# A change to a kernel

A Trainium2 kernel in raw Bass. Each change is traced through the code before it is run; then its result is given, and at the end why.

## The inputs

From the reference program:

~~~python
D_MODEL = 1024
BATCH = 1
SEQ = 512
DEPTH = 2
HEAD_DIM = 64
ROPE_THETA = 500000.0
ROT_DIMS = HEAD_DIM // 4
NORM_EPS = 1e-6
D_FF = 2816
Q_BLOCK = 128
MASK_BIG = 1e30
NSA_HEADS = 8
NSA_KV_GROUPS = 2
NSA_HPG = NSA_HEADS // NSA_KV_GROUPS
CMP_LEN = 32
CMP_STRIDE = 16
CMP_HIDDEN = 2 * HEAD_DIM
SEL_LEN = 64
SEL_TOPN = 16
SEL_LOCAL = 2
WIN_LEN = 512
DIL_HEADS = 8
DIL_PAIRS = ((128, 1), (512, 4), (2048, 16))
MLA_HEADS = 16
MLA_Q_RANK = 256
MLA_KV_RANK = 128
MLA_NOPE = 64
MLA_ROPE = 32
MLA_V = 64
NSA_Q_W = NSA_HEADS * HEAD_DIM
NSA_KV_W = NSA_KV_GROUPS * HEAD_DIM
NSA_GATE_W = 3 * NSA_HEADS
DIL_W = DIL_HEADS * HEAD_DIM
EVEN_IN_SPLITS = (NSA_Q_W,) + (NSA_KV_W,) * 6 + (NSA_GATE_W,) + (DIL_W,) * 3
EVEN_IN_W = sum(EVEN_IN_SPLITS)
EVEN_OUT_W = NSA_Q_W + DIL_W
MLA_IN_W = MLA_Q_RANK + MLA_KV_RANK + MLA_ROPE
N_EVEN = (DEPTH + 1) // 2
N_ODD = DEPTH // 2
CTX_LEN = 256
GRID_W = 64
N_MIXERS = 3
MIXER_POOL = 0
MIXER_ATTN = 1
MIXER_RET = 2
ATTN_HEADS = 8
def setup_inputs(seed=0):
    out = dict(first_inputs(seed))
    for name, value in second_inputs(seed + 1).items():
        if name != "x":
            out[name + "_2"] = value
    return out
def setup_inputs(seed=0):
    import zlib
    import numpy as np
    out = dict(_drawn_inputs(seed))
    spreads = {}
    factors = {'ffn1_norm': 4.299,
     'ffn2_norm': 4.75,
     'mix_norm': 6.912,
     'nsa_cmp_pos_k': 8.0,
     'nsa_cmp_pos_v': 2.686,
     'mla_q_norm': 8.0,
     'mla_kv_norm': 8.0,
     'final_norm': 2.759,
     'ctx_2': 5.181,
     'ada_b_2': 3.743,
     'pool_b_2': 8.0,
     'pool_scale_2': 3.966,
     'attn_q_gain_2': 8.0,
     'attn_k_gain_2': 8.0,
     'ffn_conv_b_2': 32.722}
    for name, (base, spread) in spreads.items():
        noise = np.random.default_rng([zlib.crc32(name.encode()), seed]).standard_normal(out[name].shape)
        drawn = base * np.exp(spread * noise) if base else spread * noise
        out[name] = jnp.asarray(drawn.astype(out[name].dtype))
    for name, factor in factors.items():
        out[name] = (out[name] * factor).astype(out[name].dtype)
    return out
~~~

## The kernel

This version passes the check below. Parts that the changes do not touch are left out, as marked.

~~~python
from contextlib import ExitStack
import concourse.bass as bass
from concourse import mybir
import numpy as np
F32 = mybir.dt.float32
F32R = mybir.dt.float32r
ALU = mybir.AluOpType
ACT = mybir.ActivationFunctionType
AX = mybir.AxisListType
P = 128
D_MODEL = 1024
KT = D_MODEL // P
# ... lines 13 to 97 left out
        self.sem, self.planned = sem, 0
    def plan(self, n):
        first = self.planned
        self.planned += n
        return first
class Phase:
    def __init__(self, kind, first=0, n=0, half=0, norm=None, stream=None, mod=None, layer=None, wg=None, wu=None, wd=None,
                 xT=None, x_sig=None, T=None, xin=0, units=0, full=False, per_t=0, tab_in=0, work=None, mask=None, dim=0, heads=None,
                 later=(), ada=None):
        self.kind = kind
        self.first, self.n, self.half, self.norm, self.stream, self.mod, self.layer, self.wg = first, n, half, norm, stream, mod, layer, wg
# ... lines 109 to 115 stand in the diff
          "mla_w_ukv", "mla_w_out", "final_norm", "c_2", "ctx_2", "c_ctx_2", "ada_w_2", "ada_b_2", "norm_w_2",
          "pool_w_2", "pool_b_2", "pool_scale_2", "attn_w_qkv_2", "attn_q_gain_2", "attn_k_gain_2", "attn_w_o_2",
          "ffn_w_up_2", "ffn_conv_w_2", "ffn_conv_b_2", "ffn_w_down_2")
def build(nc, w, tables, out):
    ctx = ExitStack()
    with ctx:
# ... lines 122 to 134 left out
        a_hi = sb("a_hi", [P, KT, SEQ], F32R)
        a_lo = sb("a_lo", [P, KT, SEQ], F32R)
# ... lines 137 to 143 left out
        sq_sum = sb("sq_sum", [P, SEQ], F32)
        t1 = sb("t1", [P, SEQ], F32)
        t2 = sb("t2", [P, SEQ], F32)
# ... lines 147 to 150 left out
        mod = sb("mod", [P, 2, 2, 2, 8], F32)
# ... lines 152 to 251 left out
        ps = ctx.enter_context(nc.psum_tensor("ps", [P, 8, 512], F32))
# ... lines 253 to 265 left out
        x_done = sem("x_done")
        c_done = sem("c_done")
        a_hi_s = sem("a_hi_s")
        a_lo_s = sem("a_lo_s")
        sq_s = sem("sq_s")
        sum_s = sem("sum_s")
# ... lines 272 to 280 left out
        down_s = sem("down_s")
# ... lines 282 to 344 left out
        phases = []
# ... lines 346 to 353 left out
        def F_hi(f):
# ... lines 355 to 359 left out
                return F_last[:, :]
# ... lines 361 to 370 stand in the diff
            side.sq0, side.sum0, side.ss0 = c_sq_s.plan(KT), c_sum_s.plan(KT), c_ss_s.plan(1)
            side.root0, side.rstd0 = c_root_s.plan(1), c_rstd_s.plan(1)
            if mod is not None:
                side.unit0, side.aff0, side.hi0, side.lo0 = c_unit_s.plan(KT), c_aff_s.plan(KT), c_hi_s.plan(KT), c_lo_s.plan(KT)
            return side
        def pool_plan(tiles, v, sig, xT, T):
            st = Phase("pool_stage", mod=(0, 0, v), x_sig=sig, xT=xT, T=T)
            st.tiles = tiles
            st.unit0, st.pi0, st.po0, st.py0 = pool_unit_s.plan(KT), pi_s.plan(KT), po_s.plan(KT), py_s.plan(KT)
            st.hi0, st.lo0, st.step0 = pool_hi_s.plan(KT), pool_lo_s.plan(KT), pool_step.plan(4 + SUMS + KT)
# ... lines 381 to 387 stand in the diff
            ph.hid = hid_ctx if kind == "conv_ctx" else hid
# ... lines 389 to 395 stand in the diff
                ph.used0, ph.full0 = ada_used.plan(27), ada_full[0].plan(16 * 8)
                ph.turn0, ph.part0 = ada_turn.plan(3 * ph.ada[2]), ada_parts.plan(3 * ph.ada[2])
                ph.sum0_ada, ph.trc0 = ada_sum.plan(1), trc_s.plan(1)
            ph.d0 = down_s.plan(KT - 1)
            ph.x_sig.plan(KT)
            if kind in ("conv_ffn", "conv_ctx"):
                ph.cv0, ph.cx0 = conv_s.plan(2 * FT), cx_s.plan(2 * FT)
            bank_half[0] ^= 4
            return ph
        def vec(name, i=0, n=1):
            g, row, _ = VECTORS[name]
            return cols[:, g, row + i:row + i + n]
# ... lines 408 to 422 left out
        def out_plan(ph, hi, lo):
            ph.o_hi, ph.o_lo = hi, lo
            ph.tr0 = tr_s.plan(KT)
            ph.oh0, ph.ol0 = a_hi_s.plan(KT), a_lo_s.plan(KT)
            ph.d0 = down_s.plan(KT - 1)
            x_done.plan(KT)
            bank_half[0] ^= 4
# ... lines 430 to 436 stand in the diff
            ph.sg0, ph.cm0, ph.cd0, ph.ca0 = sg_s.plan(1), cm_s.plan(9), cd_s.plan(8), ca_s.plan(6)
# ... lines 438 to 467 left out
            out_plan(ph, a_hi, a_lo)
            return ph
# ... lines 470 to 476 stand in the diff
            ph.n2.rstd0, ph.n2.nrm0, ph.n2.ahi0, ph.n2.alo0 = rstd_s.plan(2), nrm_s.plan(3), a_hi_s.plan(3), a_lo_s.plan(3)
# ... lines 478 to 490 left out
        for l in range(2):
# ... lines 492 to 497 left out
            ffn_phase("ffn", w["ffn2_w_gate"][l], w["ffn2_w_up"][l], w["ffn2_w_down"][l],
                      norm=("ffn2_norm", 8 * l), ada=(l, 3, 2 - l), side=(None, ((0, 1, 1),))[l])
        phases[-1].pool_out = pooled
        def v_at(first, it, step):
            return first if it is None else it * step + first
        def attn_phase():
            ph = phase("attn", [CHUNK] * 16 + [CHUNK] * 8)
            ph.x_sig, ph.xin = x_done, x_done.planned
# ... lines 506 to 512 stand in the diff
            ph.rs0, ph.rc0, ph.nrm0, ph.ev0 = rs_s.plan(10), rc_s.plan(10), nrm_s.plan(10), ev_s.plan(4)
# ... lines 514 to 524 left out
            ph.first_splits = splits[0:4]
# ... lines 526 to 535 stand in the diff
        conv_c.xdone0 = x_done.planned
        xs = Phase("x_pool", xin=x_done.planned)
        xs.sq0, xs.sum0, xs.ss0, xs.root0, xs.rstd0 = sq_s.plan(2 * KT), sum_s.plan(2 * KT), ss_s.plan(2), root_s.plan(2), rstd_s.plan(2)
        x_done.plan(KT)
# ... lines 540 to 546 stand in the diff
        conv_c.after = conv_x
        attn_phase()
        conv_y = conv_phase(1, "x", 0)
        conv_y.nrm0, conv_y.aff0 = nrm_s.plan(KT), aff_s.plan(KT)
        ph = phase("store", [])
        ph.xin = x_done.planned
        ph.tv0, ph.vt0 = tv_s.plan(8), vt_s.plan(8)
        def attn_items():
# ... lines 555 to 576 left out
                items.append(group)
# ... lines 578 to 583 stand in the diff
            def load(dst, src, what):
                sp.dma_start(dst, src).then_inc(what.sem, 16)
                what.plan(16)
# ... lines 587 to 629 left out
            for ph in phases:
                b = ph.first
                if ph.kind == "conv_ctx":
                    wg = ph.wg.rearrange("(k p) f -> p k f", p=P)
                    wu = ph.wu.rearrange("(k p) f -> p k f", p=P)
# ... lines 635 to 642 left out
                elif ph.kind in ("ffn", "conv_ffn"):
                    wg = ph.wg.rearrange("(k p) f -> p k f", p=P)
                    wu = ph.wu.rearrange("(k p) f -> p k f", p=P)
# ... lines 646 to 743 left out
        def _(pe):
# ... lines 745 to 847 left out
            def project_out(ph, src, n0):
                half = ph.half
                for k in range(KT):
                    if k >= 4:
                        pe.wait_ge(a_lo_s.sem, ph.ol0 + k - 3)
# ... lines 853 to 861 left out
                for k in range(KT - 2):
                    w_ready(n0 + k)
                    pe.wait_ge(a_lo_s.sem, ph.ol0 + k + 1)
                    for m in range(KT):
                        if k == 0 and m == 4:
                            pe.wait_ge(a_lo_s.sem, ph.ol0 + KT)
# ... lines 868 to 877 left out
            def fold_ada(prev, bank, taken=True):
# ... lines 879 to 884 left out
                last.then_inc(ada_sum.sem, 1)
# ... lines 886 to 892 stand in the diff
                mm(ps[:, (ph.half + 7) % 8, 0:CTX], ones[:, :], spare(2), start=True, stop=True).then_inc(c_ss_s.sem, 1)
            def pool_product(st, n, m, dst):
                at = m // 2 % 2 * 512 + m % 2 * P
                for kt in range(2):
# ... lines 897 to 899 left out
                    last = three(dst, w_hi[:, n % SLOTS, cut], w_lo[:, n % SLOTS, cut], st.tiles.hi[:, src, :], st.tiles.lo[:, src, :],
                                 kt == 0, kt == 1)
                return last
            for ph in phases:
                b = ph.first
                if ph.kind == "even":
                    half = ph.half
                    for g in range(6):
# ... lines 908 to 911 left out
                        for j in range(4):
# ... lines 913 to 915 left out
                            for kk in range(2):
                                k = 2 * j + kk
                                if g == 0:
                                    pe.wait_ge(a_lo_s.sem, ph.al0 + k + 1)
                                for t in range(3 if g == 2 else 4):
                                    def cols_of(tensor):
                                        part = tensor[:, s, kk * W:(kk + 1) * W]
                                        at = 152 if (g, t) == (2, 2) else t * P
                                        return part[:, at:at + P]
                                    last = three(ps[:, bank0 + t, :], cols_of(w_hi), cols_of(w_lo), a_hi[:, k, :], a_lo[:, k, :],
                                                 k == 0, k == KT - 1)
                            last.then_inc(w_used.sem, 1)
                        if g == 0:
                            feature_sum(ph, SEQ)
                            fold_ada(ph.before, (half + 5) % 8)
# ... lines 931 to 999 left out
                elif ph.kind == "mla":
                    half = ph.half
                    for j in range(4):
                        n = b + j
                        w_ready(n)
                        for kk in range(2):
                            k = 2 * j + kk
                            pe.wait_ge(a_lo_s.sem, ph.al0 + k + 1)
                            for t in range(4):
                                at, width = ((0, P), (P, P), (2 * P, P), (320, 96))[t]
                                at += kk * 416
                                last = three(ps[0:width, half + t, :], w_hi[:, n % SLOTS, at:at + width],
                                             w_lo[:, n % SLOTS, at:at + width], a_hi[:, k, :], a_lo[:, k, :], k == 0, k == KT - 1)
                        last.then_inc(w_used.sem, 1)
                    feature_sum(ph, SEQ)
                    fold_ada(ph.before, (half + 5) % 8)
                    n2 = ph.n2
                    pe.wait_ge(root_s.sem, ph.root0 + 1)
                    pe.wait_ge(sum_s.sem, n2.sum0 + 2)
                    mm(ps[:, (half + 4) % 8, :], ones[:, :], sq_sum[:, :], start=True, stop=True).then_inc(ss_s.sem, 1)
                    pe.wait_ge(sum_s.sem, n2.sum0 + 3)
                    mm(ps[:, (half + 5) % 8, :], ones[:, :], sq_sum[:, :], start=True, stop=True).then_inc(ss_s.sem, 1)
# ... lines 1022 to 1025 left out
                    for h in range(16):
# ... lines 1027 to 1029 left out
                        pe.wait_ge(a_lo_s.sem, n2.alo0 + 2)
# ... lines 1031 to 1042 left out
                    pe.wait_ge(a_lo_s.sem, n2.alo0 + 3)
                    for h in range(16):
# ... lines 1045 to 1052 left out
                        if h % 8 == 7:
                            i0 = 4 * (h // 8)
# ... lines 1055 to 1090 left out
                elif ph.kind == "attn":
# ... lines 1092 to 1143 left out
                    for g in range(4):
                        T = CTX if g == 0 else SEQ
                        ready, ready0 = (c_lo_s, ph.ctx.lo0) if g == 0 else (a_lo_s, ph.lat.al0)
# ... lines 1147 to 1327 left out
        def split_lo(dve, n, it=None, step=0):
# ... lines 1329 to 1338 left out
            nc.vector.tensor_tensor(w_lo[:, s, 0:width], w_raw[:, s, 0:width], w_hi[:, s, 0:width].bitcast(F32),
                                    ALU.subtract).then_inc(lo_made.sem, 1)
        @block.scalar
        def _(act):
            do = nc.scalar.activation
            def gained_input(ph):
                T, x = ph.T, ph.xT
                name, i0 = ph.norm
                for k in range(KT):
                    act.wait_ge(ph.x_sig.sem, ph.xin - KT + k + 1)
# ... lines 1349 to 1362 stand in the diff
                act.wait_ge(nrm_s.sem, ph.nrm0 + k + 1)
                do(t, t, ACT.Identity, scale=gain, bias=shift).then_inc(aff_s.sem, 1)
                act.wait_ge(aff_s.sem, ph.aff0 + k + 1)
                do(a_hi[:, k, 0:ph.T], t, ACT.Copy).then_inc(a_hi_s.sem, 1)
            def side_square(side, k):
                act.wait_ge(c_done.sem, side.xin - KT + k + 1)
                if k >= 2:
                    act.wait_ge(c_sum_s.sem, side.sum0 + k - 1)
                do(spare(k % 2), ctx_T[:, k, :], ACT.Square).then_inc(c_sq_s.sem, 1)
# ... lines 1372 to 1374 left out
            def side_tile(side, k):
# ... lines 1376 to 1380 left out
                do(a_hi[:, k, 0:CTX], t, ACT.Copy).then_inc(c_hi_s.sem, 1)
# ... lines 1382 to 1388 left out
            def pool_high(st, k):
                act.wait_ge(py_s.sem, st.py0 + k + 1)
                do(st.tiles.hi[:, k, :], st.tiles.out[:, k % 2, :], ACT.Copy).then_inc(pool_hi_s.sem, 1)
            def pool_result(st, m, t, src):
                v = st.mod[2]
                if m >= 2:
                    act.wait_ge(st.x_sig.sem, st.xin + m - 1)
# ... lines 1396 to 1431 left out
            def split_out(ph, n0):
                for k in range(KT):
                    act.wait_ge(tr_s.sem, ph.tr0 + k + 1)
                    do(ph.o_hi[:, k, :], ps[:, ph.half + k % 4, :], ACT.Copy).then_inc(a_hi_s.sem, 1)
# ... lines 1436 to 1448 left out
            for ph in phases:
                b = ph.first
                if ph.kind == "even":
                    gained_input(ph)
# ... lines 1453 to 1458 stand in the diff
                    for i in range(7):
# ... lines 1460 to 1493 left out
                elif ph.kind == "mla":
# ... lines 1495 to 1500 stand in the diff
                        act.wait_ge(ev_s.sem, ph.ev0 + t + 1)
                        if t == 2:
                            act.wait_ge(sum_s.sem, n2.sum0 + 1)
                        do((t1, t2, t1)[t][:, :], F_mla[:, t, :], ACT.Square).then_inc(sq_s.sem, 1)
                    for i, (t, dims) in enumerate(((rstd, 256), (t2, P))):
# ... lines 1506 to 1510 left out
                    for t in range(3):
                        act.wait_ge(nrm_s.sem, n2.nrm0 + t + 1)
                        do(c_hi[:, t, :], F_mla[:, t, :], ACT.Copy).then_inc(a_hi_s.sem, 1)
# ... lines 1514 to 1530 left out
# ... lines 1531 to 1536 stand in the diff
                    items = attn_items()
                    def out_of_psum(g):
                        for i, item in enumerate(items[g]):
# ... lines 1540 to 1549 left out
                            do(sq_att[:, i, 0:T], src, ACT.Square).then_inc(head_sq_s.sem, 1)
# ... lines 1551 to 1558 left out
                    def values(g):
                        for i, item in enumerate(items[g]):
# ... lines 1561 to 1565 left out
                            do(v_att[:, kb:kb + T // P, (vi % 2) * P:(vi % 2 + 1) * P],
                               ps[:, (ph.half + 4 * (g % 2)) % 8 + i - 2, 0:T].rearrange("p (c f) -> p c f", f=P), ACT.Copy)\
# ... lines 1568 to 1575 stand in the diff
                    out_of_psum(0)
                    root(ph.lat)
                    for k in range(KT):
                        normed_tile(ph.lat, k)
# ... lines 1580 to 1598 left out
                            .then_inc(vt_s.sem, 1)
# ... lines 1600 to 1608 stand in the diff
                                if m % 2 == 0:
                                    done, n = ((pool_mm_s, ph.pool_out.mm0 + m // 4 + 1), (w_used, b0 + m // 4 + 1))[m // 2 % 2]
                                    act.wait_ge(done.sem, n)
                                pool_result(st, m, spare(4 + m % 2), ps[:, (ph.half + 4 + m // 2) % 8, CTX * (m % 2):CTX * (m % 2) + CTX])
                        root(ph)
# ... lines 1614 to 1621 stand in the diff
                        split_hi(act, b + 2)
                        split_hi(act, b + 3)
                    def conv_column(j, side, f, it):
                        at = 2 * P + (ph.layer * 3 + j) * 2 * FT if j < 3 else 4 * P + 8 + ph.layer * 2 * FT
                        at += side * FT + f
                        return cols[:, :, :].rearrange("p a b -> p (a b)")[:, bass.ds(v_at(at, it, 2), 1)]
                    def gated(f, it=None):
                        if ph.kind != "ffn":
                            for side, t in enumerate((t1, t2)):
# ... lines 1631 to 1635 left out
                                if side == 0:
                                    act.wait_ge(cx_s.sem, v_at(ph.cx0 + 2 * f + 1, it, 4))
                                    do(t1[:, 0:T], t1[:, 0:T], ACT.Silu).then_inc(silu_s.sem, 1)
                        else:
                            act.wait_ge(gate_s.sem, v_at(ph.g0 + f + 1, it, 2))
                            do(t1[:, 0:T], t1[:, 0:T], ACT.Silu).then_inc(silu_s.sem, 1)
# ... lines 1642 to 1743 left out
        def _(dve):
            v = nc.vector
            steps = [0]
            def own(ins):
# ... lines 1748 to 1760 stand in the diff
                v.tensor_tensor((t1, t2)[k % 2][:, 0:ph.T], ph.xT[:, k, :], rstd[:, 0:ph.T], ALU.mult).then_inc(nrm_s.sem, 1)
            def rest_tile(ph, k):
                dve.wait_ge(a_hi_s.sem, ph.a0 + k + 1)
                v.tensor_tensor(a_lo[:, k, 0:ph.T], (t1, t2)[k % 2][:, 0:ph.T], a_hi[:, k, 0:ph.T].bitcast(F32),
                                ALU.subtract).then_inc(a_lo_s.sem, 1)
# ... lines 1766 to 1774 left out
            def side_rest(side, k):
                dve.wait_ge(c_hi_s.sem, side.hi0 + k + 1)
                v.tensor_tensor(a_lo[:, k, 0:CTX], (t1, t2)[k % 2][:, 0:CTX], a_hi[:, k, 0:CTX].bitcast(F32),
                                ALU.subtract).then_inc(c_lo_s.sem, 1)
            def side_unit(side, k):
# ... lines 1780 to 1782 left out
                v.tensor_tensor((t1, t2)[k % 2][:, 0:CTX], ctx_T[:, k, :], c_rstd[:, :], ALU.mult).then_inc(c_unit_s.sem, 1)
# ... lines 1784 to 1787 left out
            def pool_minus(st, k):
                out = st.tiles.out[:, k % 2, :]
                dve.wait_ge(po_s.sem, st.po0 + k + 1)
                v.scalar_tensor_tensor(out, out, 0.5 / (1 << k // 2), st.tiles.into[:, k % 2, PAD:PAD + st.T],
                                       ALU.mult, ALU.subtract).then_inc(py_s.sem, 1)
# ... lines 1793 to 1893 left out
            def rest_out(ph, n0):
                half = ph.half
                for k in range(KT):
                    dve.wait_ge(a_hi_s.sem, ph.oh0 + k + 1)
                    v.tensor_tensor(ph.o_lo[:, k, :], ps[:, half + k % 4, :], ph.o_hi[:, k, :].bitcast(F32), ALU.subtract)\
                     .then_inc(a_lo_s.sem, 1)
# ... lines 1900 to 1911 left out
                for m in range(KT):
# ... lines 1913 to 1917 left out
                    if ph.kind == "attn":
                        v.scalar_tensor_tensor(x_T[:, m, :], src, ada[:, 1, 0, 16 + m:17 + m], x_T[:, m, :], ALU.mult, ALU.add)\
# ... lines 1920 to 1925 stand in the diff
            dve.wait_ge(load_x.sem, load_x.planned)
            own(v.tensor_tensor(fold[:, :], ident[:, 0:32], ident[:, 32:64], ALU.add))
            own(v.tensor_tensor(fold[:, :], fold[:, :], ident[:, 64:96], ALU.add))
            own(v.tensor_tensor(fold[:, :], fold[:, :], ident[:, 96:128], ALU.add))
# ... lines 1930 to 1937 left out
            for k in range(KT):
                dve.wait_ge(tr_s.sem, k + 1)
                v.tensor_copy(x_T[:, k, :], ps[:, 4 + k % 4, :]).then_inc(x_done.sem, 1)
# ... lines 1941 to 1949 left out
            for ph in phases:
                b = ph.first
                if ph.kind == "even":
                    half = ph.half
                    gained_rest(ph)
                    tile = 0
# ... lines 1956 to 1961 stand in the diff
                        if c % 4 == 3:
                            g = c // 4
                            dve.wait_ge(w_used.sem, b + c + 1)
                            for t in range(3 if g == 2 else 4):
                                by = sq_sum if tile in (0, 1, 2, 3, 11, 12, 13, 14) else rstd
# ... lines 1967 to 1974 left out
                    for r in range(len(ROPED) + 2):
                        if r < len(ROPED):
# ... lines 1977 to 1979 left out
                            v.tensor_tensor((t1, t2)[r % 2][:, :], ps[:, r % 2, :], rope[:, 1, :], ALU.mult).then_inc(rs_s.sem, 1)
                        if 1 <= r <= len(ROPED):
# ... lines 1982 to 1984 left out
                            v.tensor_tensor(F[:, f, :], F[:, f, :], (t1, t2)[(r - 1) % 2][:, :], ALU.add).then_inc(rd_s.sem, 1)
# ... lines 1986 to 2041 left out
                    attention(ph.nsa, ph.qk0 + 7)
# ... lines 2043 to 2048 stand in the diff
                    items = attn_items()
                    v.tensor_scalar(att_gain[:, :], vec("attn_q_gain_2"), -P ** -0.5, None, ALU.mult).then_inc(md_s.sem, 1)
                    def heads(g):
                        for i, item in enumerate(items[g]):
# ... lines 2053 to 2056 left out
                            if item["rope"] is not None:
# ... lines 2058 to 2066 left out
                                v.tensor_tensor(dst, dst, t, ALU.add).then_inc(nrm_s.sem, 1)
# ... lines 2068 to 2072 left out
                    def values(g):
                        for i, item in enumerate(items[g]):
# ... lines 2075 to 2079 left out
                                dve.wait_ge(tv_s.sem, ph.tv0 + vi - 1)
# ... lines 2081 to 2086 stand in the diff
                    heads(0)
# ... lines 2088 to 2099 left out
                elif ph.kind == "mla":
                    half, n2 = ph.half, ph.n2
                    gained_rest(ph)
                    v.tensor_scalar(mla_gain[:, :], vec("mla_q_norm", 0, 2), -96 ** -0.5, None, ALU.mult).then_inc(kr_s.sem, 1)
# ... lines 2104 to 2109 stand in the diff
                        r0, r1 = (64, 96) if t == 3 else (0, P)
                        v.tensor_tensor(F_mla[r0:r1, t, :], ps[r0:r1, half + t, :], rstd[r0:r1, :], ALU.mult).then_inc(ev_s.sem, 1)
                    for i, (r, tiles) in enumerate(((rstd, (0, 1)), (t2, (2,)))):
# ... lines 2113 to 2115 left out
                        for t in tiles:
# ... lines 2117 to 2119 left out
                    for t in range(3):
                        dve.wait_ge(nrm_s.sem, n2.nrm0 + t + 1)
                        dve.wait_ge(a_hi_s.sem, n2.ahi0 + t + 1)
                        v.tensor_tensor(c_lo[:, t, :], F_mla[:, t, :], c_hi[:, t, :].bitcast(F32), ALU.subtract).then_inc(a_lo_s.sem, 1)
                    dve.wait_ge(tab_s.sem, ph.tab0 + 64)
                    dve.wait_ge(rp_s.sem, ph.rp0 + 1)
                    v.tensor_tensor(t1[64:96, :], ps[64:96, (half + 6) % 8, :], rope_mla[64:96, 1, :], ALU.mult).then_inc(rs_s.sem, 1)
                    dve.wait_ge(rs_s.sem, ph.rs0 + 1)
                    dve.wait_ge(rc_s.sem, ph.rc0 + 1)
                    v.tensor_tensor(F_mla[64:96, 3, :], F_mla[64:96, 3, :], t1[64:96, :], ALU.add).then_inc(rd_s.sem, 1)
# ... lines 2130 to 2136 left out
                    for h in range(17):
# ... lines 2138 to 2143 left out
                        if h >= 1:
                            dve.wait_ge(rs_s.sem, ph.rs0 + h + 1)
                            dve.wait_ge(rc_s.sem, ph.rc0 + h + 1)
                            v.tensor_tensor(q_mla[64:96, h - 1, :], q_mla[64:96, h - 1, :], (t1, t2)[(h - 1) % 2][64:96, :],
                                            ALU.add).then_inc(rd_s.sem, 1)
                    attention(ph.att)
                    rest_out(ph, b + 10)
# ... lines 2151 to 2159 stand in the diff
                                dve.wait_ge(pt_s.sem, st.pt0 + m + 1)
                                v.tensor_tensor(ctx_T[:, m, :], ctx_T[:, m, :], spare(4 + m % 2), ALU.add).then_inc(c_done.sem, 1)
# ... lines 2162 to 2167 stand in the diff
                        split_lo(dve, b + 3)
                    def conv_column(j, side, f, it):
                        at = 2 * P + (ph.layer * 3 + j) * 2 * FT + side * FT + f
                        return cols[:, :, :].rearrange("p a b -> p (a b)")[:, bass.ds(v_at(at, it, 2), 1)]
                    def convolved(f, it):
                        for side, (t, mid, mid0) in enumerate(((t1, gate_s, ph.g0), (t2, up_s, ph.u0))):
                            src = ps[:, half + 2 * (f % 2) + side, :]
                            dve.wait_ge(conv_s.sem, v_at(ph.cv0 + 2 * f + side + 1, it, 4))
                            v.scalar_tensor_tensor(t[:, 1:T], src[:, 0:T - 1], conv_column(0, side, f, it), t[:, 1:T],
                                                   ALU.mult, ALU.add).then_inc(mid.sem, 1)
                            dve.wait_ge(mid.sem, v_at(mid0 + f + 1, it, 2))
                            v.scalar_tensor_tensor(t[:, 0:T - 1], src[:, 1:T], conv_column(2, side, f, it), t[:, 0:T - 1],
                                                   ALU.mult, ALU.add).then_inc(cx_s.sem, 1)
                    def scaled(f, it):
# ... lines 2182 to 2185 left out
                        v.tensor_tensor(t1[:, 0:T], ps[:, f2, 0:T], rstd[:, 0:T], ALU.mult).then_inc(gate_s.sem, 1)
                        dve.wait_ge(w_used.sem, v_at(b + 2 * f + 2, it, 4))
                        v.tensor_tensor(t2[:, 0:T], ps[:, f2 + 1, 0:T], rstd[:, 0:T], ALU.mult).then_inc(up_s.sem, 1)
                        dve.wait_ge(up_s.sem, v_at(ph.u0 + f + 1, it, 2))
                    def gated(f, it=None):
# ... lines 2191 to 2196 left out
                        if it is None:
                            v.tensor_tensor(ph.hid[:, f, 0:T], t1[:, 0:T], t2[:, 0:T], ALU.mult).then_inc(h_s.sem, 1)
# ... lines 2199 to 2300 left out
                    def ada_turns(i):
# ... lines 2302 to 2309 left out
                        v.tensor_reduce(ada_part[:, c, 32 * u:32 * u + 32], ada_turned[:, :].rearrange("p (b q) -> p b q", q=32),
                                        AX.X, ALU.add).then_inc(ada_parts.sem, 1)
# ... lines 2312 to 2332 left out
                    for m in range(KT):
# ... lines 2334 to 2336 left out
                            dve.wait_ge(w_used.sem, b + ph.n)
# ... lines 2338 to 2343 stand in the diff
            def add_squares(ph):
                T = ph.T
                for k in range(KT):
                    pool.wait_ge(sq_s.sem, ph.sq0 + k + 1)
                    if k == 0:
                        g.tensor_copy(sq_sum[:, 0:T], t1[:, 0:T]).then_inc(sum_s.sem, 1)
                    else:
                        pool.wait_ge(sum_s.sem, ph.sum0 + k)
                        g.tensor_tensor(sq_sum[:, 0:T], sq_sum[:, 0:T], (t1, t2)[k % 2][:, 0:T], ALU.add).then_inc(sum_s.sem, 1)
            def pool_sums(st):
                nth, T, tiles = [0], st.T, st.tiles
# ... lines 2355 to 2380 left out
            def side_squares(side):
                for k in range(KT):
                    pool.wait_ge(c_sq_s.sem, side.sq0 + k + 1)
                    if k == 0:
                        g.tensor_copy(spare(2), spare(0)).then_inc(c_sum_s.sem, 1)
                    else:
                        pool.wait_ge(c_sum_s.sem, side.sum0 + k)
# ... lines 2388 to 2395 stand in the diff
                    xs = ph.xs
                    for at in range(2 * KT):
                        k, i = divmod(at, 2)
                        pool.wait_ge(sq_s.sem, xs.sq0 + at + 1)
                        if k == 0:
                            g.tensor_copy(x_sums[:, i, :], x_sq[:, at % 4, :]).then_inc(sum_s.sem, 1)
                        else:
                            pool.wait_ge(sum_s.sem, xs.sum0 + at - 1)
                            g.tensor_tensor(x_sums[:, i, :], x_sums[:, i, :], x_sq[:, at % 4, :], ALU.add).then_inc(sum_s.sem, 1)
# ... lines 2405 to 2411 stand in the diff
                            if item["rope"] is not None:
# ... lines 2413 to 2425 stand in the diff
                    pool.wait_ge(sq_s.sem, n2.sq0 + 2)
                    pool.wait_ge(sum_s.sem, n2.sum0 + 1)
                    g.tensor_tensor(sq_sum[:, :], sq_sum[:, :], t2[:, :], ALU.add).then_inc(sum_s.sem, 1)
                    pool.wait_ge(sq_s.sem, n2.sq0 + 3)
                    pool.wait_ge(ss_s.sem, n2.ss0 + 1)
                    g.tensor_copy(sq_sum[:, :], t1[:, :]).then_inc(sum_s.sem, 1)
# ... lines 2432 to 2455 left out
~~~

## The check

Each version is built for the chip and then run in the instruction-level simulator with its race detector on. The run must end, and the outputs must be finite and agree with the reference within bounds. A version can fail by a data race, a semaphore race, a deadlock, NaN or inf, wrong values, a read of memory that it has not written, or a refusal by the build. The simulator fills memory that was never written with NaN and refuses most reads of bytes that still belong to an earlier tile.

## Change 1, to the kernel above

~~~diff
--- before.py
+++ after.py
@@ -109,7 +109,7 @@
         self.wu, self.wd, self.xT, self.x_sig, self.T, self.xin, self.units, self.full = wu, wd, xT, x_sig, T, xin, units, full
         self.per_t, self.tab_in, self.work, self.mask, self.dim, self.heads, self.later = per_t, tab_in, work, mask, dim, heads, later
         self.ada, self.before = ada, None
-        self.side, self.pool, self.pool_out, self.ready = None, None, None, False
+        self.side, self.pool, self.pool_out, self.ready, self.next = None, None, None, False, None
 INPUTS = ("x", "ffn1_norm", "ffn1_w_gate", "ffn1_w_up", "ffn1_w_down", "ffn2_norm", "ffn2_w_gate", "ffn2_w_up",
           "ffn2_w_down", "mix_norm", "ev_w_in", "ev_w_out", "nsa_cmp_pos_k", "nsa_cmp_pos_v", "nsa_cmp_k_w1",
           "nsa_cmp_k_w2", "nsa_cmp_v_w1", "nsa_cmp_v_w2", "mla_w_in", "mla_q_norm", "mla_kv_norm", "mla_w_uq",
@@ -361,10 +361,11 @@
             return F_r[:, {0: 7, 1: 9, 2: 10, 3: 19, 6: 20, 8: 21, 11: 22}[f], :]
         def x_state(stream):
             return {"x": (x_T, x_done, SEQ), "ctx": (ctx_T, c_done, CTX)}[stream]
-        def norm_plan(ph, tiles):
+        def norm_plan(ph, adds=KT - 1):
             ph.ss_bank = (ph.half + 4) % 8
+            ph.adds = adds
             ph.a0, ph.al0 = a_hi_s.plan(KT), a_lo_s.plan(KT)
-            ph.sq0, ph.sum0 = sq_s.plan(tiles), sum_s.plan(tiles)
+            ph.sq0, ph.sum0 = sq_s.plan(KT), sum_s.plan(adds)
             ph.ss0, ph.root0, ph.rstd0 = ss_s.plan(1), root_s.plan(1), rstd_s.plan(1)
         def side_plan(mod=None):
             side = Phase("side", mod=mod, xin=c_done.planned)
@@ -381,7 +382,7 @@
             st.xin, st.pt0 = sig.planned, pt_s.plan(KT)
             sig.plan(KT)
             return st
-        def ffn_phase(kind, wg, wu, wd, stream="x", side=None, **what):
+        def ffn_phase(kind, wg, wu, wd, stream="x", side=None, pooled_sums=False, **what):
             ph = phase(kind, [CHUNK] * (3 * FT + (2 if kind == "conv_ctx" else 0)), wg=wg, wu=wu, wd=wd, stream=stream, **what)
             ph.xT, ph.x_sig, ph.T = x_state(stream)
             ph.xin = ph.x_sig.planned
@@ -389,7 +390,7 @@
             if side is not None:
                 ph.side = side_plan(*side)
             if kind != "conv_ctx":
-                norm_plan(ph, KT)
+                norm_plan(ph, KT if pooled_sums else KT - 1)
             ph.g0, ph.u0, ph.silu0 = gate_s.plan(FT), up_s.plan(FT), silu_s.plan(FT)
             ph.h0, ph.hh0, ph.hl0 = h_s.plan(FT), h_hi_s.plan(FT), h_lo_s.plan(FT)
             if ph.ada is not None:
@@ -430,7 +431,7 @@
         def even_phase():
             ph = phase("even", [CHUNK] * 8 + [560] * 4 + [CHUNK] * 12 + [CHUNK] * 8, norm=("mix_norm", 0))
             ph.xT, ph.x_sig, ph.T, ph.xin = x_T, x_done, SEQ, x_done.planned
-            norm_plan(ph, KT)
+            norm_plan(ph)
             rstd_s.plan(1)
             ph.tab0, ph.ev0, ph.rp0, ph.rs0 = tab_s.plan(16 * 8), ev_s.plan(23), rp_s.plan(15), rs_s.plan(15)
             ph.rc0, ph.rd0, ph.tv0, ph.vt0 = rc_s.plan(15), rd_s.plan(15), tv_s.plan(7), vt_s.plan(7)
@@ -470,7 +471,7 @@
         def mla_phase():
             ph = phase("mla", [832] * 4 + [768] * 4 + [CHUNK] * 2 + [CHUNK] * 8, norm=("mix_norm", 8))
             ph.xT, ph.x_sig, ph.T, ph.xin = x_T, x_done, SEQ, x_done.planned
-            norm_plan(ph, KT)
+            norm_plan(ph)
             ph.tab0, ph.ev0, ph.ev20 = tab_s.plan(16 * 4), ev_s.plan(4 + 16), ev2_s.plan(16 + 8)
             ph.n2 = Phase("norm2")
             ph.n2.sq0, ph.n2.sum0, ph.n2.ss0, ph.n2.root0 = sq_s.plan(3), sum_s.plan(3), ss_s.plan(2), root_s.plan(2)
@@ -506,7 +507,7 @@
             ph.ctx = conv_x.side
             ph.ctx.T = CTX
             ph.lat = Phase("lat", xT=x_T, x_sig=x_done, T=SEQ, xin=x_done.planned, mod=(1, 0, 0), half=ph.half)
-            norm_plan(ph.lat, KT)
+            norm_plan(ph.lat)
             ph.lat.nrm0, ph.lat.aff0 = nrm_s.plan(KT), aff_s.plan(KT)
             ph.tab0, ph.ev20, ph.head_sq0, ph.head_ss0 = tab_s.plan(16 * 4), ev2_s.plan(12), head_sq_s.plan(12), head_ss_s.plan(12)
             ph.head_root0, ph.head_rstd0, ph.rd0, ph.rp0 = head_root_s.plan(12), head_rstd_s.plan(12), rd_s.plan(12), rp_s.plan(10)
@@ -526,10 +527,10 @@
             ph.att = attention_plan(heads, "full", work=work_att, mask=zeros[:, :], dim=P, later=[[x] for x in splits[4:]])
             out_plan(ph, a_hi, a_lo)
             return ph
-        def conv_phase(l, stream, v, kind="conv_ffn", side=None):
+        def conv_phase(l, stream, v, kind="conv_ffn", side=None, **what):
             up = w["ffn_w_up_2"][l]
             return ffn_phase(kind, up[:, 0:D_FF], up[:, D_FF:2 * D_FF], w["ffn_w_down_2"][l], stream=stream,
-                             mod=(l, 1, v), layer=l, side=side)
+                             mod=(l, 1, v), layer=l, side=side, **what)
         prior = phases[-1]
         conv_c = conv_phase(0, "ctx", 1, "conv_ctx")
         conv_c.input = prior.side
@@ -540,7 +541,7 @@
         conv_c.xs = xs
         conv_c.pool = pool_plan(tiles_x, 0, x_done, x_T, SEQ)
         conv_c.mm0 = pool_mm_s.plan(6)
-        conv_x = conv_phase(0, "x", 0, side=((1, 0, 1),))
+        conv_x = conv_phase(0, "x", 0, side=((1, 0, 1),), pooled_sums=True)
         conv_x.ready = True
         conv_x.ss_bank = conv_x.half
         conv_x.nrm0, conv_x.aff0 = nrm_s.plan(KT), aff_s.plan(KT)
@@ -578,6 +579,10 @@
             return items
         def ctx_down(b, k):
             return b + 2 * FT + 1 + k + (k >= 2)
+        for i, ph in enumerate(phases):
+            following = [x for x in phases[i + 1:] if x.kind != "pool"][:1]
+            ph.next = following[0] if following and following[0].kind in ("ffn", "even", "mla") else None
+        phases[-1].next = None
         block = ctx.enter_context(nc.Block())
         @block.sync
         def _(sp):
@@ -886,7 +891,7 @@
                 if taken:
                     pe.wait_ge(trc_s.sem, prev.trc0 + 1)
             def feature_sum(ph, T):
-                pe.wait_ge(sum_s.sem, ph.sum0 + KT)
+                pe.wait_ge(sum_s.sem, ph.sum0 + ph.adds)
                 mm(ps[:, ph.ss_bank, 0:T], ones[:, :], sq_sum[:, 0:T], start=True, stop=True).then_inc(ss_s.sem, 1)
             def side_sum(ph):
                 pe.wait_ge(c_sum_s.sem, ph.side.sum0 + KT)
@@ -1349,14 +1354,14 @@
                     if k == KT - 2 and ph.before is not None and ph.before.kind == "even":
                         act.wait_ge(w_used.sem, ph.first)
                     do(a_hi[:, k, 0:T], x[:, k, :], ACT.Copy, scale=vec(name, i0 + k)).then_inc(a_hi_s.sem, 1)
-                    if k >= 2:
-                        act.wait_ge(sum_s.sem, ph.sum0 + k - 1)
-                    do((t1, t2)[k % 2][:, 0:T], x[:, k, :], ACT.Square).then_inc(sq_s.sem, 1)
             def square(ph, k, first=None):
                 act.wait_ge(ph.x_sig.sem, ph.xin - KT + k + 1 if first is None else max(first, ph.xin - KT + k + 1))
                 if k >= 2:
-                    act.wait_ge(sum_s.sem, ph.sum0 + k - 1)
+                    act.wait_ge(sum_s.sem, ph.sum0 + (k - 1 if ph.adds == KT else max(1, k - 2)))
                 do((t1, t2)[k % 2][:, 0:ph.T], ph.xT[:, k, :], ACT.Square).then_inc(sq_s.sem, 1)
+            def squares(ph):
+                for k in range(KT):
+                    square(ph, k)
             def normed_tile(ph, k):
                 t = (t1, t2)[k % 2][:, 0:ph.T]
                 gain, shift = gain_columns(ph, k)
@@ -1453,6 +1458,7 @@
                     for c in range(24):
                         split_hi(act, b + c + LEAD)
                         if c == 1:
+                            squares(ph)
                             root(ph)
                     act.wait_ge(ev_s.sem, ph.ev0 + 11)
                     do(F[96:128, 10, :], F[96:128, 10, :], ACT.Sigmoid).then_inc(sg_s.sem, 1)
@@ -1495,6 +1501,8 @@
                     gained_input(ph)
                     for c in range(4):
                         split_hi(act, b + c + LEAD)
+                        if c == 1:
+                            squares(ph)
                     root(ph)
                     n2 = ph.n2
                     for t in range(3):
@@ -1531,6 +1539,7 @@
                     attention(ph.att)
                     split_out(ph, b + 10)
                 elif ph.kind == "pool":
+                    gained_input(phases[phases.index(ph) + 1])
                     split_hi(act, b + 2)
                     split_hi(act, b + 3)
                 elif ph.kind == "attn":
@@ -1568,8 +1577,7 @@
                                 .then_inc(vt_s.sem, 1)
                     split_hi(act, b + 2)
                     split_hi(act, b + 3)
-                    for k in range(KT):
-                        square(ph.lat, k)
+                    squares(ph.lat)
                     split_hi(act, b + 4)
                     split_hi(act, b + 5)
                     act.wait_ge(md_s.sem, 8)
@@ -1600,9 +1608,11 @@
                 elif ph.kind in ("ffn", "conv_ffn", "conv_ctx"):
                     T, x = ph.T, ph.xT
                     if ph.kind == "ffn":
-                        gained_input(ph)
+                        if ph.before is None or ph.before.kind != "pool":
+                            gained_input(ph)
                         split_hi(act, b + 2)
                         split_hi(act, b + 3)
+                        squares(ph)
                         if ph.pool_out is not None:
                             st, b0 = ph.pool_out.pool, ph.pool_out.first
                             for m in range(KT):
@@ -1614,8 +1624,7 @@
                     else:
                         if ph.kind == "conv_ffn" and not ph.ready:
                             act.wait_ge(md_s.sem, 7)
-                            for k in range(KT):
-                                square(ph, k)
+                            squares(ph)
                             root(ph)
                             for k in range(KT):
                                 normed_tile(ph, k)
@@ -1748,13 +1757,24 @@
                 steps[0] += 1
                 ins.then_inc(dve_step.sem, 1)
                 dve.wait_ge(dve_step.sem, steps[0])
-            def gained_rest(ph):
+            def gained_tile(ph, k):
                 T, x = ph.T, ph.xT
                 name, i0 = ph.norm
-                for k in range(KT):
-                    dve.wait_ge(a_hi_s.sem, ph.a0 + k + 1)
-                    v.scalar_tensor_tensor(a_lo[:, k, 0:T], x[:, k, :], vec(name, i0 + k), a_hi[:, k, 0:T].bitcast(F32),
-                                           ALU.mult, ALU.subtract).then_inc(a_lo_s.sem, 1)
+                dve.wait_ge(a_hi_s.sem, ph.a0 + k + 1)
+                v.scalar_tensor_tensor(a_lo[:, k, 0:T], x[:, k, :], vec(name, i0 + k), a_hi[:, k, 0:T].bitcast(F32),
+                                       ALU.mult, ALU.subtract).then_inc(a_lo_s.sem, 1)
+            def gained_rest(ph):
+                for k in range(KT) if ph is phases[0] else (KT - 1,):
+                    gained_tile(ph, k)
+            def add_squares(ph):
+                T = ph.T
+                for k in range(1, KT):
+                    dve.wait_ge(sq_s.sem, ph.sq0 + k + 1)
+                    if k == 1:
+                        v.tensor_tensor(sq_sum[:, 0:T], t1[:, 0:T], t2[:, 0:T], ALU.add).then_inc(sum_s.sem, 1)
+                    else:
+                        dve.wait_ge(sum_s.sem, ph.sum0 + k - 1)
+                        v.tensor_tensor(sq_sum[:, 0:T], sq_sum[:, 0:T], (t1, t2)[k % 2][:, 0:T], ALU.add).then_inc(sum_s.sem, 1)
             def unit_tile(ph, k):
                 if k >= 2:
                     dve.wait_ge(a_lo_s.sem, ph.al0 + k - 1)
@@ -1920,6 +1940,8 @@
                          .then_inc(x_done.sem, 1)
                     else:
                         v.tensor_tensor(x_T[:, m, :], src, x_T[:, m, :], ALU.add).then_inc(x_done.sem, 1)
+                    if ph.next is not None and m >= 1:
+                        gained_tile(ph.next, m - 1)
             own(v.memset(ones[:, :], 1.0))
             own(v.memset(eps[:, 0:1], EPS))
             own(v.memset(eps[:, 1:2], EPS * EPS))
@@ -1956,6 +1978,7 @@
                     for c in range(24):
                         split_lo(dve, b + c + LEAD)
                         if c == 1:
+                            add_squares(ph)
                             inverse_root(ph)
                             v.tensor_scalar(sq_sum[:, :], rstd[:, :], -HD ** -0.5, None, ALU.mult).then_inc(rstd_s.sem, 1)
                             dve.wait_ge(rstd_s.sem, ph.rstd0 + 2)
@@ -2043,6 +2066,7 @@
                     attention(ph.dil)
                     rest_out(ph, b + 24)
                 elif ph.kind == "pool":
+                    gained_rest(phases[phases.index(ph) + 1])
                     split_lo(dve, b + 2)
                     split_lo(dve, b + 3)
                 elif ph.kind == "attn":
@@ -2081,6 +2105,8 @@
                             v.tensor_copy(vT_att[:, vi % 2, 0:T], ps[:, (ph.half + 4 * (g % 2)) % 8 + i, 0:T]).then_inc(ev_s.sem, 1)
                     for c in range(4):
                         split_lo(dve, b + c + LEAD)
+                        if c == 1:
+                            add_squares(ph.lat)
                     values(0)
                     inverse_root(ph.lat)
                     normed_rest(ph.lat)
@@ -2104,6 +2130,8 @@
                     dve.wait_ge(kr_s.sem, ph.kr0 + 1)
                     for c in range(4):
                         split_lo(dve, b + c + LEAD)
+                        if c == 1:
+                            add_squares(ph)
                     inverse_root(ph)
                     dve.wait_ge(w_used.sem, b + 4)
                     for t in range(4):
@@ -2151,9 +2179,11 @@
                 elif ph.kind in ("ffn", "conv_ffn", "conv_ctx"):
                     T, x, half = ph.T, ph.xT, ph.half
                     if ph.kind == "ffn":
-                        gained_rest(ph)
+                        if ph.before is None or ph.before.kind != "pool":
+                            gained_rest(ph)
                         split_lo(dve, b + 2)
                         split_lo(dve, b + 3)
+                        add_squares(ph)
                         if ph.pool_out is not None:
                             st = ph.pool_out.pool
                             for m in range(KT):
@@ -2162,6 +2192,7 @@
                         inverse_root(ph)
                     else:
                         if ph.kind == "conv_ffn" and not ph.ready:
+                            add_squares(ph)
                             inverse_root(ph)
                             normed_rest(ph)
                         split_lo(dve, b + 2)
@@ -2338,6 +2369,8 @@
                         gain = 0.5 if ph.kind == "ffn" else ada[:, ph.layer, ph.mod[2], 40 + m:41 + m]
                         v.scalar_tensor_tensor(x[:, m, :], ps[:, (half + 4 + m) % 8, 0:T], gain, x[:, m, :],
                                                ALU.mult, ALU.add).then_inc(ph.x_sig.sem, 1)
+                        if ph.next is not None and m >= 1:
+                            gained_tile(ph.next, m - 1)
         @block.gpsimd
         def _(pool):
             g = nc.gpsimd
@@ -2388,8 +2421,6 @@
                         g.tensor_tensor(spare(2), spare(2), spare(k % 2), ALU.add).then_inc(c_sum_s.sem, 1)
             for ph in phases:
                 if ph.kind in ("ffn", "conv_ffn"):
-                    if not ph.ready:
-                        add_squares(ph)
                     if ph.side is not None:
                         side_squares(ph.side)
                 elif ph.kind == "conv_ctx":
@@ -2405,7 +2436,6 @@
                     pool_sums(ph.pool)
                     add_squares(ph.after)
                 elif ph.kind == "attn":
-                    add_squares(ph.lat)
                     pool.wait_ge(tab_s.sem, ph.tab0 + 64)
                     for group in attn_items():
                         for item in group:
@@ -2413,13 +2443,11 @@
                                 pool.wait_ge(rp_s.sem, ph.rp0 + item["rope"] + 1)
                                 g.tensor_tensor(item["dst"], item["dst"], grid[:, 0, :], ALU.mult).then_inc(rc_s.sem, 1)
                 elif ph.kind == "even":
-                    add_squares(ph)
                     pool.wait_ge(tab_s.sem, ph.tab0 + 16 * 8)
                     for r, f in enumerate(ROPED):
                         pool.wait_ge(rp_s.sem, ph.rp0 + r + 1)
                         g.tensor_tensor(F[:, f, :], F[:, f, :], rope[:, 0, :], ALU.mult).then_inc(rc_s.sem, 1)
                 elif ph.kind == "mla":
-                    add_squares(ph)
                     n2 = ph.n2
                     pool.wait_ge(sq_s.sem, n2.sq0 + 1)
                     g.tensor_copy(sq_sum[:, :], t1[:, :]).then_inc(sum_s.sem, 1)
~~~

### Trace

1. Diff in order.
 - `Phase` gains `next`. `norm_plan` stores `adds` (7 by default) and plans `sum_s` by it.
 - `conv_x` alone gets `pooled_sums=True` (8 adds).
 - A loop sets `ph.next`, skipping "pool". `feature_sum` waits for `sum0 + ph.adds`.
 - ACT: squares leave `gained_input` and become `squares(ph)`, placed after weight splits; the wait in `square` changes. The "pool" phase now issues the following ffn's `gained_input`.
 - DVE: `gained_tile(ph.next, m - 1)` runs inside both residual loops, and `gained_rest` keeps only tile 7 except for `phases[0]`. `add_squares` moves to DVE.
 - Pool: the matching `add_squares` calls go, except the one for `ph.after`.
 - Touched: a_hi, a_lo, t1, t2, sq_sum, x_T, and a_hi_s, a_lo_s, sq_s, sum_s.

2. Do the counts agree? DVE's `add_squares` runs k=1..7, seven increments. k=1 waits `sq0 + 2` and writes t1+t2; k=2 waits `sum0 + 1`; k=7 waits `sum0 + 6`. PE waits `sum0 + 7`, equal to the plan. `conv_x` has `ready = True`, so DVE skips it, and Pool's `add_squares(ph.after)` makes eight increments against `adds` = 8. `conv_y` is not ready and gets 7 from DVE. `ph.lat` gets 7. `conv_ctx` skips `norm_plan`. The counts match.

3. Can ACT overwrite a square before it is added? With 7 adds, ACT waits `sum0 + max(1, k - 2)`. k=2 writes t1 after add 1, which read squares 0 and 1. k=3 writes t2, also after add 1. k=4 waits 2, and add 2 read square 2 from t1. k=7 waits 5, and add 5 read square 5 from t2. For `conv_x` the branch gives k-1, matching Pool's copy plus adds. Each overwrite has its reader counted first.

4. Are sq_sum and sum_s ordered between DVE and Pool? In mla, Pool's `g.tensor_copy(sq_sum[:, :], t1[:, :])` waits `n2.sq0 + 1`. That ACT square waits `ev_s`, incremented by DVE after `inverse_root`, which depends on PE's read of the sum. So DVE's seven adds and the PE read precede Pool's write. The next DVE write of sq_sum comes after DVE has passed the second norm's chain through ss, root and `nrm_s`. In "even", `v.tensor_scalar(sq_sum...)` follows `inverse_root`, after the PE read. In conv_c Pool first waits `xs.sq0`, squares of the x that DVE finished. The Trainium skill states that a DVE read after a DVE write needs a semaphore even on one engine; the wait `sum0 + k - 1` supplies it.

5. Do the new squares positions deadlock? "even": ACT issues `split_hi(b + 1 + LEAD)`, squares, root; DVE issues the matching `split_lo`, adds, `inverse_root`. PE's g=0 loop uses four chunks before `feature_sum`, and the root was already at c == 1, so the chunk supply there is unchanged. mla: both engines do squares and adds at c == 1, with two splits after. ffn: both after `b + 3`. attn: ACT squares sit between b+3 and b+4, and DVE adds sit at c == 1; the pairing of b+2 and b+3 in the old ACT order implies LEAD = 2. ACT's squares depend only on `x_done` and DVE adds. No cycle appears.

6. Does DVE block in a residual loop? At m=1, `gained_tile(next, 0)` waits `a0 + 1`. ACT's `gained_input` first waits `xin - KT + 1`, which DVE incremented at m=0. At m=7, tile 6 waits `a0 + 7`; ACT needs `x_done` of tile 6, given at m=6, plus, after "even", `act.wait_ge(w_used.sem, ph.first)`, which is PE's last out-projection chunk. The outputs use eight distinct banks, `(half + 4 + m) % 8` in ffn, so that tail does not show PE needing DVE's release. Tile 7 waits in `gained_rest`, after DVE has issued x tile 7. The unseen ACT tail of ffn cannot be traced here; in the previous order it already had to finish before `gained_input`.

7. Does an early a_lo write reach data PE still reads? "even" outputs through `out_plan(ph, a_hi, a_lo)`. `project_out` runs k = 0..5 outermost over all m, so once tile 0 is complete those six slices are finished. DVE writes a_lo tile 0 after m=1, tile 5 after m=6. Tile 6 is written after m=7, tile 7 later; by then PE has finished. The a_hi writes for 6 and 7 keep their w_used wait. If mla shares a_lo, the same schedule protects a_lo. In ffn the gate and up products, which read a_lo, must finish before the down products can take all eight banks. The hidden-split storage is left out.

8. Does the pool detour work? mla's `next` skips "pool" and is the following ffn, so DVE blocks on that ffn's a_hi inside mla's residual. ACT's "pool" branch now issues `gained_input(phases[phases.index(ph) + 1])` before its splits, so no pool split stands in front. DVE's "pool" branch issues tile 7. Both engines then skip it in ffn by `ph.before.kind != "pool"`. That test needs `before` to be the immediately preceding phase; its assignment is left out, but `gained_input` and `fold_ada` use it in that sense. a_hi_s and a_lo_s increments remain in plan order, since those of split_out and rest_out precede them on their engines.

9. Is every ffn/even/mla tile made once? `phases[0]` makes 0..7. Each later one gets 0..6 from the previous residual and 7 from its own branch, or from the "pool" branch for the ffn after it. attn, the convs and the last ffn have `next` None. So coverage is complete. x_T read by the later squares stays stable, since its next write follows that phase's norm chain.

10. Are the moved operands legal and late reads safe? The DVE add has fp32 SBUF inputs all starting at partition 0. In the last ffn, pool results were already after the squares on ACT; removing Pool's adder removes no printed guard of banks half+4 to half+7.

11. The riskiest new access is `gained_tile` writing a_lo during "even"'s out-projection. It is closed by the k-outer loop over six slices and by `act.wait_ge(w_used.sem, ph.first)` for slices 6 and 7. No printed line leads to a failure, so the forecast is a pass, with residual doubt over the omitted tails and `before`.

Verdict before the run: it passes the check (chance of passing: 83 in 100).

### Result

The version failed with a data race.

~~~text
PsumBankConflict: PSUM bank conflict (core 0): PE WRITE(ps) and the earlier DVE READ(ps) both use PSUM bank 6, partitions 0-31, and nothing orders them: the earlier instruction is DVE instruction #271 and engine PE is only synchronized with DVE instructions through #270.
Prior Instruction I-16617 : DVE TensorScalarPtr wait:S[down_s]>=3 out=[dt.float32@x_T_49_set+1024:[[4096, 128], [1, 512]]] in=[dt.float32@ps_set+3072:[[4096, 128], [1, 512]], 0.5, dt.float32@x_T_49_set+1024:[[4096, 128], [1, 512]]] op0=AluOpType.mult reverse0=False op1=AluOpType.add reverse1=False apply_transpose=False is_tensor_scalar_addr=False is_scalar_tensor_tensor=True is_tensor_tensor_scan=False negate_second_output=False  update:S[x_done]++1
Current Instruction I-2173 :  PE Matmult out=[dt.float32@ps_set+3072:[[4096, 128], [1, 512]]] in=[dt.float32r@a_hi_51_set:[[4096, 128], [1, 512]], dt.float32r@w_hi_54_set+2304:[[4096, 128], [1, 128]]] start_tensor_calc=True stop_tensor_calc=False tile_size=(128, 128) tile_position=(0, 0) 
~~~

## Trying a fix

The PE `Matmult` writes bank 6 (3072 / 512), unordered after DVE #271, a residual read with `down_s` >= 3, hence m = 2 of the first ffn, half 0. In "even", half 4, k = 0 writes banks 4 to 7 behind `al0 + 1` alone. That wait formerly followed all residuals. The added `gained_tile(ph.next, m - 1)` puts tile 0 after m = 1, as #270, covering only banks 4 and 5. PE must wait for m = 3; tile 2 follows it, so `al0 + 3` suffices without moving tiles back. mla has the same slip. Separately, `gained_input` moved ahead of the pool splits. If mla's left-out projection uses `a_hi`, those splits likely guarded slices 6 and 7; a `w_used` wait at the pool's `first` replaces that order.

~~~diff
--- before.py
+++ after.py
@@ -922,5 +922,5 @@
                                 k = 2 * j + kk
                                 if g == 0:
-                                    pe.wait_ge(a_lo_s.sem, ph.al0 + k + 1)
+                                    pe.wait_ge(a_lo_s.sem, ph.al0 + max(k + 1, 3))
                                 for t in range(3 if g == 2 else 4):
                                     def cols_of(tensor):
@@ -1010,5 +1010,5 @@
                         for kk in range(2):
                             k = 2 * j + kk
-                            pe.wait_ge(a_lo_s.sem, ph.al0 + k + 1)
+                            pe.wait_ge(a_lo_s.sem, ph.al0 + max(k + 1, 3))
                             for t in range(4):
                                 at, width = ((0, P), (P, P), (2 * P, P), (320, 96))[t]
@@ -1352,6 +1352,6 @@
                 for k in range(KT):
                     act.wait_ge(ph.x_sig.sem, ph.xin - KT + k + 1)
-                    if k == KT - 2 and ph.before is not None and ph.before.kind == "even":
-                        act.wait_ge(w_used.sem, ph.first)
+                    if k == KT - 2 and ph.before is not None and ph.before.kind in ("even", "pool"):
+                        act.wait_ge(w_used.sem, (ph.before if ph.before.kind == "pool" else ph).first)
                     do(a_hi[:, k, 0:T], x[:, k, :], ACT.Copy, scale=vec(name, i0 + k)).then_inc(a_hi_s.sem, 1)
             def square(ph, k, first=None):
~~~

At `al0 + 3` DVE has finished residuals 0 to 3, the readers of all four banks that k = 0 writes in "even" and mla. Those tiles depend only on projections PE has already issued, so no cycle arises, and no planned count changes. The pool wait needs only mla's chunks. Remaining doubt lies in the left-out ffn and pool products on PE, which may lean on the old order; a pass is likelier than not. Chance of passing: 77 in 100.

The patched version passed the check.

The run confirms that the three waits together pass the check; the patched version was not run on a chip. It cures the fault with more order than needed: at k = 0, t = 0 to 2 also wait for residual 3, while the early a_lo tiles stay. mla is mended alike. The pool wait is a guess at left-out lines; no run tested it alone.

## Why change 1 failed

The deciding rule is in the message and on the Trainium skill's PSUM page: two engines must be ordered on a bank and quadrant. Before the change, DVE's queue order put every a_lo tile after all eight residuals, so the count that PE awaited also released the banks. On a chip, overlap raises `PSUM_COLLISION`, and an early product overwrites an unread one; whether the timings overlap there was not run.

The trace in hindsight. Step 6 stopped short. It noted "The outputs use eight distinct banks, `(half + 4 + m) % 8` in ffn" but asked only whether DVE would block, never which phase writes those banks next.

The printed `bank_half[0] ^= 4`, mla's `ps[0:width, half + t, :]` and `ph.al0 + k + 1` show it: after one a_lo increment, t=2 and t=3 have no wait for residuals 2 and 3. Step 11's "No printed line leads to a failure" was therefore false.

Step 7 tested the early a_lo write only for its own bytes, and step 11 named that as the riskiest access. A following ffn's first pair likely uses `half` and `half + 1`, which residuals 0 and 1 cover. Steps 2 to 5 dealt with counts and squares; the patched version left those as they were and passed.

To carry over. When a producer's instruction is moved ahead of others on its queue, list what its semaphore count used to imply for every waiter, including PSUM banks the waiter rewrites, and recheck each with the new prefix of instructions.
